# A change to a kernel

A Trainium2 kernel in raw Bass. Each change is traced through the code before it is run; then its result is given, and at the end why.

## The inputs

From the reference program:

~~~python
D_MODEL = 1024
BATCH = 1
SEQ = 512
DEPTH = 2
GRID_W = 64
CTX_LEN = 256
N_MIXERS = 2
N_SSD_LAYERS = (DEPTH + N_MIXERS - 1) // N_MIXERS
N_ATTN_LAYERS = DEPTH // N_MIXERS
EPS = 1e-6
SSD_EXPAND = 2
D_INNER = SSD_EXPAND * D_MODEL
SSD_HEADDIM = 64
SSD_HEADS = D_INNER // SSD_HEADDIM
SSD_GROUPS = 8
SSD_HPG = SSD_HEADS // SSD_GROUPS
D_STATE = 128
CONV_W = 5
SSD_CHUNK = 128
CONV_DIM = D_INNER + 2 * SSD_GROUPS * D_STATE
SSD_IN_DIM = 2 * D_INNER + 2 * SSD_GROUPS * D_STATE + 2 * SSD_HEADS
HEAD_DIM = 64
N_Q_HEADS = D_MODEL // HEAD_DIM
N_KV_HEADS = 4
Q_PER_KV = N_Q_HEADS // N_KV_HEADS
D_ATTN = N_Q_HEADS * HEAD_DIM
QKV_DIM = (N_Q_HEADS + 2 * N_KV_HEADS) * HEAD_DIM
ROPE_AXIS_DIM = HEAD_DIM // 2
ROPE_THETA = 10000.0
Q_BLOCK = 128
N_EXPERTS = 16
D_EXPERT = D_MODEL
EC_CAPACITY = 2
DEPTH_2 = 1
CHUNK = 64
N_MEM = 256
BRANCH_WIDTH = 512
N_BRANCH = 3
LRU_WIDTH = BRANCH_WIDTH
LRU_BLOCKS = 8
LRU_BLOCK = LRU_WIDTH // LRU_BLOCKS
CONV_WIDTH = 4
LRU_C = 8.0
def setup_inputs(seed=0):
    out = dict(first_inputs(seed))
    for name, value in second_inputs(seed + 1).items():
        if name != "x":
            out[name + "_2"] = value
    return out
def setup_inputs(seed=0):
    import zlib
    import numpy as np
    out = dict(_drawn_inputs(seed))
    spreads = {}
    factors = {'attn_q_norm_w': 8.0,
     'attn_k_norm_w': 8.0,
     'lru_b_a_2': 22.642,
     'lru_b_x_2': 8.0,
     'pool_scale_2': 4.909,
     'b_gate_2': 8.0,
     'g_mix_post_2': 3.454,
     'g_mem_pre_2': 4.44,
     'g_mem_kv_2': 2.959,
     'g_mem_post_2': 13.894,
     'g_ffn_pre_2': 11.422,
     'g_ffn_post_2': 22.021}
    for name, (base, spread) in spreads.items():
        noise = np.random.default_rng([zlib.crc32(name.encode()), seed]).standard_normal(out[name].shape)
        drawn = base * np.exp(spread * noise) if base else spread * noise
        out[name] = __import__('jax').numpy.asarray(drawn.astype(out[name].dtype))
    for name, factor in factors.items():
        out[name] = (out[name] * factor).astype(out[name].dtype)
    return out
~~~

## The kernel

This version passes the check below. Parts that the changes do not touch are left out, as marked.

~~~python
import itertools
from contextlib import ExitStack
import numpy as np
import concourse.bass as bass
from concourse import mybir
F32 = mybir.dt.float32
F32R = mybir.dt.float32r
BF16 = mybir.dt.bfloat16
ALU = mybir.AluOpType
ACT = mybir.ActivationFunctionType
AX = mybir.AxisListType
P = 128
# ... lines 13 to 23 left out
G = 8
# ... lines 25 to 66 left out
        first, before = len(self.ends), self.marks
# ... lines 68 to 72 left out
        before, blocks_before, out = self.marks, self.blocks_p, []
# ... lines 74 to 86 left out
        k, ks, cols, _ = blocks[m]
# ... lines 88 to 96 left out
        k, ks, cols, _ = blocks[m]
# ... lines 98 to 162 left out
class Stage:
    def __init__(self, env, base):
        self.env = env
        self.at = base
    def __enter__(self):
        self.es = ExitStack()
        self.bank = self.env.sem_banks[self.env.stage % 2]
# ... lines 170 to 182 left out
    def sem(self, name):
        num = self.bank[self.n]
# ... lines 185 to 204 left out
def carve_r(env, name, at, shape, dtype=F32R):
# ... lines 206 to 217 left out
def flat_rows(ap):
# ... lines 219 to 224 stand in the diff
        total = sum(n for _, n in PARAM_ROWS)
# ... lines 226 to 241 left out
        ps = env.ps
# ... lines 243 to 274 left out
        def _(pe):
            pe.wait_ge(masks, 2)
# ... lines 277 to 282 stand in the diff
                dve.wait_ge(turned, t + 1)
                dve.tensor_copy(env.cols[:, t * P:(t + 1) * P], ps[:, t, 0:P]).then_inc(copied, 1)
# ... lines 285 to 295 left out
def col(env, name, i=0):
    a = env.col_at[name] + i
    return env.cols[:, a:a + 1]
class Modulate:
    def __init__(self, env, st, chunks, banks, keep=()):
        self.env, self.chunks, self.banks, self.keep = env, chunks, banks, keep
# ... lines 302 to 328 left out
    def products(self, pe, i, k):
        env, bank = self.env, self.banks[0]
# ... lines 331 to 336 left out
        for q in range(KD):
            j = 32 * (q % 4)
            mm = pe.matmul(env.ps[j:j + 32, bank, :], self.cond[:, q, :], w[:, q, :], start=q < 4, stop=q >= 4,
                           skip_group_check=True)
# ... lines 341 to 363 left out
    def file(self, dve, i):
        env, (layer, c) = self.env, self.chunks[i]
        q = {0: 0, 1: 1, 3: 2, 4: 3}.get(c // 2)
        dve.wait_ge(self.turned, i + 1)
        if q is not None:
# ... lines 369 to 371 left out
            if q in (1, 3):
                dve.drain()
                a = env.col_at["norm1_w" if q == 1 else "norm2_w"] + layer * KD + 4 * (c % 2)
                dve.scalar_tensor_tensor(dst, dst, 1.0, env.cols[:, a:a + 4].unsqueeze(1).broadcast_to([P, 2, 4]), ALU.add, ALU.mult)
# ... lines 376 to 383 left out
class ModulateFours:
    def __init__(self, env, st, chunks, banks, keep=()):
        self.env, self.chunks, self.banks, self.keep = env, chunks, banks, keep
# ... lines 387 to 416 left out
    def products(self, pe, i, k):
        env, bank = self.env, self.banks[0]
# ... lines 419 to 424 left out
        for q in range(KD):
            j = 32 * (q % 4)
            mm = pe.matmul(env.ps[j:j + 32, bank, :], self.cond[:, q, :], w[:, q, :], start=q < 4, stop=q >= 4,
                           skip_group_check=True)
# ... lines 429 to 434 left out
    def sums(self, pe, b):
# ... lines 436 to 438 left out
        for j in range(4):
            mm = pe.matmul(self.env.ps[32 * j:32 * j + 32, self.banks[1], :], self.pick, self.part[:, j, :], start=True, stop=True,
                           skip_group_check=True)
# ... lines 442 to 454 left out
    def file(self, dve, b):
        env = self.env
        dve.wait_ge(self.turned, b + 1)
        turned = env.ps[:, self.banks[1], :].rearrange("p (k r) -> p r k", r=P)
        for i in range(4):
# ... lines 460 to 465 left out
            if q in (1, 3):
                dve.drain()
                a = env.col_at["norm1_w" if q == 1 else "norm2_w"] + layer * KD + 4 * (c % 2)
                dve.scalar_tensor_tensor(dst, dst, 1.0, env.cols[:, a:a + 4].unsqueeze(1).broadcast_to([P, 2, 4]), ALU.add, ALU.mult)
# ... lines 470 to 477 left out
def prologue(env, base, hT):
    ps, ring = env.ps, env.ring_
# ... lines 480 to 482 left out
    with Stage(env, base) as st:
# ... lines 484 to 503 left out
        def _(pe):
            def turn(n):
# ... lines 506 to 509 left out
                for j in range(o // P, (o + m) // P):
# ... lines 511 to 520 stand in the diff
            for n in range(4, 6):
                turn(n)
# ... lines 523 to 526 left out
            mod.products(pe, 3, at[3])
            mod.sums(pe, 3)
# ... lines 529 to 534 stand in the diff
                act.wait_ge(env.x0_in, 16 * NT)
                act.drain()
# ... lines 537 to 578 left out
def norm_turn(env, base, src, hT, groups, width=D, token_out=None, load=None, keep=None, ssd=False, ahead=(), first=None, tiled=False):
    parts = isinstance(hT, tuple)
    ps, ring = env.ps, env.ring_
    nt = sum(g[1] for g in groups)
    kd = width // P
    with Stage(env, base) as st:
# ... lines 585 to 599 left out
        parted, inverse, high = st.sem("parts_made"), st.sem("rstd_ready"), st.sem("high_parts")
# ... lines 601 to 625 left out
        def _(pool):
            if ssd:
                pool.wait_ge(d_in, 16)
                for i in range(nt):
                    pool.wait_ge(xt_in[i % 2], 16 * (i // 2 + 1))
                    v = xb[:, i % 2, :].rearrange("p (h e) -> p h e", e=HD)
                    pool.tensor_tensor(v, v, dsk.unsqueeze(2).broadcast_to([P, H, HD]), ALU.mult).then_inc(dx, 1)
# ... lines 633 to 637 left out
        def _(act):
# ... lines 639 to 665 left out
            for gi, (_, m, sc, sh) in enumerate(groups):
                for k in range(kd):
# ... lines 668 to 671 left out
                    elif parts:
                        act.wait_ge(turned, n + 1)
                        if n >= 2:
                            act.wait_ge(parted, n - 1)
# ... lines 676 to 684 left out
        def _(dve):
# ... lines 686 to 713 left out
            for gi, (_, m, sc, sh) in enumerate(groups):
                for k in range(kd):
                    if parts:
                        o = groups[gi][0] * P
                        w, hi, lo = whole[:, n % 2, 0:m * P], hT[0][:, k, o:o + m * P], hT[1][:, k, o:o + m * P]
                        if sh:
# ... lines 720 to 722 left out
                            dve.tensor_tensor(lo, w, hi, ALU.subtract).then_inc(parted, 1)
                        else:
                            dve.wait_ge(high, n + 1)
                            dve.scalar_tensor_tensor(lo, ps[:, n % 8, 0:m * P], sc(k), hi, ALU.mult, ALU.subtract).then_inc(parted, 1)
# ... lines 727 to 737 left out
        def _(pe):
# ... lines 739 to 747 left out
            for first, m, _, _ in groups:
                pe.wait_ge(scaled, first - t0 + m)
                for k in range(kd):
                    if n >= 8 and not groups[0][3]:
                        pe.wait_ge(parted, n - 7)
# ... lines 753 to 775 left out
def ssd_project(env, t, base):
    ps, ring, ins = env.ps, env.ring_, env.ins
    nz, nx = DI // HALF, (DI + 2 * G * NS) // HALF
    ft = nx * 4
    with Stage(env, base) as st:
# ... lines 781 to 815 left out
        def _(sp):
# ... lines 817 to 839 left out
            for par in range(2):
                sp.wait_ge(z_out[par], 16 * (nz * NT // 2))
                sp.wait_ge(tm_out[par], 16 * 12)
# ... lines 843 to 848 stand in the diff
                for k in range(KD):
                    mm = products(pe, ps[0:2 * H, 5 - j, 0:w_], (hi[:, k, :], lo[:, k, :]),
# ... lines 851 to 889 left out
            for f in range(ft):
# ... lines 891 to 908 left out
                if n < mod.n:
                    if f % 4 == 1:
                        mod.products(pe, n, at[n])
                    elif f % 16 == 14:
# ... lines 913 to 918 stand in the diff
            ring.cut(pool, blocks, views)
# ... lines 920 to 958 left out
        def _(dve):
# ... lines 960 to 962 left out
            dve.tensor_tensor(r3, r3, env.dtb[:].unsqueeze(1).broadcast_to([P, NT, 2 * H]), ALU.add)
# ... lines 964 to 973 left out
            dve.tensor_tensor(t.a[:], t.dt[:], alog[:].unsqueeze(1).broadcast_to([P, NT, 2 * H]), ALU.mult)
# ... lines 975 to 1005 left out
def ssd_scan(env, t, base):
    ps = env.ps
# ... lines 1008 to 1026 left out
    with Stage(env, base) as st:
# ... lines 1028 to 1079 left out
        def _(pe):
# ... lines 1081 to 1084 left out
            for c in range(NT):
                for d in range(2):
# ... lines 1087 to 1092 stand in the diff
            def front(u):
                if u >= len(full):
                    return
                m, _, i, c, g = units[full[u]]
                for d in range(2):
                    if u >= 1:
                        pe.wait_ge(exp_s, 2 * u + d - 1)
                    pe.matmul(spread_at(u, d), env.ident_b[:], env.mask_b[:, d:d + 1, :].broadcast_to([P, HPG, P]),
                              start=True, stop=False, skip_group_check=True)
                    k = d * G + g
                    pe.matmul(spread_at(u, d), sel[:, k:k + 1].broadcast_to([P, P]), acB[:, c, :], start=False, stop=True,
                              skip_group_check=True).then_inc(bc_s, 1)
# ... lines 1105 to 1141 left out
            for n in range(len(units)):
# ... lines 1143 to 1148 stand in the diff
            act.wait_ge(sums, 1)
# ... lines 1150 to 1189 left out
        def _(pool):
            pool.wait_ge(sums_v, 1)
            hv = lambda x: x.rearrange("p (h e) -> p h e", e=HD)
            def scale_x(m, g0, g1):
# ... lines 1194 to 1198 left out
                sp_ = lambda x: x[:, c, d * H + g0 * HPG:d * H + g1 * HPG].unsqueeze(2).broadcast_to([P, n_h, HD])
# ... lines 1200 to 1207 left out
            for n, (m, d, i, c, g) in enumerate(units):
                yv = t.y[:, c, g * W:(g + 1) * W]
                if skips(n):
# ... lines 1211 to 1214 left out
                    last = pool.tensor_tensor(hv(yv if fresh else dx), hv(xs[:, m % 2, g * W:(g + 1) * W]),
                                              dsk[:, g * HPG:(g + 1) * HPG].unsqueeze(2).broadcast_to([P, HPG, HD]), ALU.mult)
# ... lines 1217 to 1236 left out
        def _(dve):
# ... lines 1238 to 1257 left out
            def weights(u):
# ... lines 1259 to 1265 left out
                dve.tensor_tensor(four(a, P), four(a, P), cb_at(u).unsqueeze(1).broadcast_to([P, HPG, P]), ALU.mult).then_inc(mt_s, 1)
# ... lines 1267 to 1292 left out
def project_add(env, base, X, hT, kd, gate=None, norm=None, load=None, out=None, ahead=None):
    ps, ring = env.ps, env.ring_
    nk = -(-kd // KD)
    with Stage(env, base) as st:
# ... lines 1297 to 1302 left out
        sizes = [min(KD, kd - c * KD) for c in range(nk)]
# ... lines 1304 to 1397 left out
def project_add_turn(env, base, X, hT, kd, norm, parts, gain, ahead, keep=None, memory=None):
    ps, ring = env.ps, env.ring_
    with Stage(env, base) as st:
# ... lines 1401 to 1405 left out
        weighed, summed, kept = st.sem("first_halves_weighed"), st.sem("rows_summed"), st.sem("copy_kept")
        row_squared, row_eps, row_rooted = st.sem("rows_squared"), st.sem("rows_eps_in"), st.sem("rows_rooted")
        scaled, turned, high, parted = st.sem("rows_scaled"), st.sem("turned"), st.sem("high_parts"), st.sem("parts_made")
# ... lines 1409 to 1420 left out
        bank = (lambda k: (4, 5, 6, 7, 0, 1, 4, 5)[k]) if memory is not None else (lambda k: k)
# ... lines 1422 to 1435 left out
        def _(pe):
# ... lines 1437 to 1439 left out
            def keys(f):
                w = cut_parts(main + f)
                pe.wait_ge(weighed, f // 2 + 1)
# ... lines 1443 to 1446 left out
            def values(b):
                w = cut_parts(main + 4 + b)
                for t in range(nm):
                    if b == 0:
                        pe.wait_ge(weighed, t + 3)
# ... lines 1452 to 1456 left out
            def turn(ks):
                pe.wait_ge(scaled, NL)
                for k in ks:
                    if k in (4, 5):
                        pe.wait_ge(keys_out, k - 3)
                    elif k >= 6:
                        pe.wait_ge(parted, k - 5)
                    for j in range(NL):
                        tr = pe.transpose(ps[:, bank(k), j * P:(j + 1) * P], o[:, j, k * P:(k + 1) * P], env.ident[:])
                    tr.then_inc(turned, 1)
            for m in range(main):
                n, q = m // pairs, m % pairs
                hi, lo = cut_parts(m)
                for j in range(NL):
                    for k in (2 * q, 2 * q + 1):
                        mm = products(pe, ps[:, 4 * n + j, :], tuple(x[:, k, j * P:(j + 1) * P] for x in hT),
                                      (hi[:, k % 2, :], lo[:, k % 2, :]), k == 0, k == kd - 1)
# ... lines 1474 to 1485 stand in the diff
            values(0)
# ... lines 1487 to 1492 left out
        def _(act):
# ... lines 1494 to 1508 left out
            def highs(ks):
                for k in ks:
                    act.wait_ge(turned, k + 1)
                    act.activation(parts[0][:, k, :], ps[:, bank(k), :], ACT.Copy, scale=gain(k)).then_inc(high, 1)
# ... lines 1513 to 1550 left out
        def _(dve):
# ... lines 1552 to 1575 left out
            def lows(ks):
                for k in ks:
                    dve.wait_ge(high, k + 1)
                    dve.scalar_tensor_tensor(parts[1][:, k, :], ps[:, bank(k), :], gain(k), parts[0][:, k, :],
                                             ALU.mult, ALU.subtract).then_inc(parted, 1)
            dve.wait_ge(row_in, 16)
            for j in range(NL):
                weigh(0, j).then_inc(weighed, 1)
# ... lines 1584 to 1605 left out
def gate_out(env, base, y, rstd, parts, X, gates, load):
    ps, ring = env.ps, env.ring_
# ... lines 1608 to 1610 left out
    with Stage(env, base) as st:
# ... lines 1612 to 1625 left out
        bank = lambda b: ps[:, 6 + b % 2, :]
# ... lines 1627 to 1641 left out
        def _(pe):
            def turn(p, b):
# ... lines 1644 to 1650 left out
                for k in range(4):
                    a = (4 * b + k) * P
                    tr = pe.transpose(bank(b)[:, k * P:(k + 1) * P], y[:, i, a:a + P], env.ident[:])
                tr.then_inc(turned, 1)
            def product(m, i):
# ... lines 1656 to 1658 left out
                for k in (2 * q, 2 * q + 1):
# ... lines 1660 to 1667 stand in the diff
                    pe.wait_ge(low, 4 * p + b // 2 + 1)
# ... lines 1669 to 1684 left out
        def _(act):
# ... lines 1686 to 1697 left out
            for p, i in enumerate(order):
# ... lines 1699 to 1702 left out
                for b in range(4):
                    act.wait_ge(turned, 4 * p + b + 1)
                    act.activation(quad(parts[i][0], b), bank(b), ACT.Copy).then_inc(high, 1)
# ... lines 1706 to 1710 left out
        def _(dve):
            def lows(p):
                for b in range(4):
                    dve.wait_ge(high, 4 * p + b + 1)
                    hi, lo = (quad(x, b) for x in parts[order[p]])
                    dve.tensor_tensor(lo, bank(b), hi, ALU.subtract).then_inc(low, 1)
# ... lines 1717 to 1754 left out
def dispatch(env, layer, X, nt, start, top):
    ps = env.ps
# ... lines 1757 to 1760 left out
    with Stage(env, nt * D) as st:
# ... lines 1762 to 1804 left out
        def _(pe):
# ... lines 1806 to 1814 left out
            def quarter_logits(u):
                _, bank, col_, m = parts[u]
# ... lines 1817 to 1874 left out
        def _(dve):
# ... lines 1876 to 1888 left out
            def quarters_out(u):
                _, bank, col_, m = parts[u]
                dve.wait_ge(sums, u + 1)
                dve.tensor_copy(quarters[:, u * NL * P:(u * NL + m) * P], ps[:, bank, col_:col_ + m * P]).then_inc(sums_out, 1)
# ... lines 1893 to 1974 left out
def experts_columns(env, layer, X, nt, stream):
    ps, ring = env.ps, env.ring_
# ... lines 1977 to 1979 left out
    S = sum(m for _, m in segs)
    with Stage(env, 0) as st:
# ... lines 1982 to 1995 left out
        used, read = st.sem("inputs_used"), st.sem("outputs_used")
# ... lines 1997 to 2002 left out
        A, G, C, Y, Z, T = range(6)
        half = lambda n: slice(n * HALF, (n + 1) * HALF)
        def released(n):
            e, c = divmod(n, CHUNKS)
            return (used, 2 * e + c // 2 + 1) if c < 4 else (read, 2 * e + c - 3)
# ... lines 2008 to 2051 left out
        def _(pe):
            def groups(bank, n, xs, ws, first, last):
                for i, (x, w) in enumerate(zip(xs, ws)):
                    mm = pe.matmul(ps[i * n:(i + 1) * n, bank, :], x, w, start=first, stop=last, skip_group_check=True)
# ... lines 2056 to 2062 left out
            def inputs(e, c):
# ... lines 2064 to 2067 left out
                def of_latents(i):
                    for k in range(4):
                        x = xg[:, (4 * c + k) * S:(4 * c + k) * S + L]
                        mm = groups((A, G)[i], L, [x] * 2, [w[i][:, k, half(q)] for q in range(2)], (c, k) == (0, 0), (c, k) == (1, 3))
# ... lines 2072 to 2082 left out
                else:
                    if ctx:
                        of_contexts().then_inc(c_s, 1)
# ... lines 2086 to 2091 stand in the diff
                if e:
                    pe.wait_ge(hT_s, e)
# ... lines 2094 to 2113 left out
                for c in range(2):
# ... lines 2115 to 2123 left out
                    pe.wait_ge(hT_s, e + 1)
                    for j in range(4):
# ... lines 2126 to 2131 stand in the diff
                act.wait_ge(turned, e + 1)
# ... lines 2133 to 2140 left out
            for e in range(E):
# ... lines 2142 to 2146 left out
                act.activation(sa, ps[:, A, :], ACT.Silu).then_inc(sa_s, 1)
# ... lines 2148 to 2155 left out
        def _(dve):
            dve.wait_ge(g2_in, a1 * 2)
            for e in range(E):
# ... lines 2159 to 2162 left out
                dve.wait_ge(used, 2 * (e + 1))
# ... lines 2164 to 2175 left out
                dve.scalar_tensor_tensor(y[e % 2], ps[:, Y, :], env.gates[:, e:e + 1], g2, ALU.mult, ALU.mult).then_inc(y_s, 1)
def experts_combined(env, layer, X, stream, hidden, gain, follow, base):
    ps, ring = env.ps, env.ring_
    L = PICK[0]
    with Stage(env, NL * D) as st:
# ... lines 2181 to 2191 left out
        used, read = st.sem("inputs_used"), st.sem("outputs_used")
# ... lines 2193 to 2198 left out
        flipped, high, parted = st.sem("rows_turned"), st.sem("high_parts"), st.sem("parts_made")
        st.at = base
        part = follow(st, parted)
        block = st.block()
        A, G, Y, T = 0, 1, 3, 5
        spare = (2, 4, 7)
        half = lambda n: slice(n * HALF, (n + 1) * HALF)
        def released(n):
            e, c = divmod(n, CHUNKS)
            return (used, 2 * e + c // 2 + 1) if c < 4 else (read, 2 * e + c - 3)
# ... lines 2209 to 2240 left out
        def _(pe):
            def groups(bank, x, ws, first, last):
                for i, w in enumerate(ws):
                    mm = pe.matmul(ps[i * L:(i + 1) * L, bank, :], x, w, start=first, stop=last, skip_group_check=True)
# ... lines 2245 to 2251 left out
            def inputs(e, c):
# ... lines 2253 to 2255 left out
                for i, bank in enumerate((A, G)):
                    w = stream.view(n + i)
                    for k in range(4):
                        x = xg[:, (4 * c + k) * L:(4 * c + k + 1) * L]
                        mm = groups(bank, x, [w[:, k, half(q)] for q in range(2)], (c, k) == (0, 0), (c, k) == (1, 3))
                    if (c, i) == (1, 0):
                        mm.then_inc(a_s, 1)
                mm.then_inc(used, 1)
# ... lines 2264 to 2274 left out
            for e in range(E):
# ... lines 2276 to 2293 left out
                for c in range(2):
# ... lines 2295 to 2299 left out
                    for j in range(4):
                        if last and j != 1:
                            pe.wait_ge(stream.pieces[max(j - 1, 0)], 16)
                        mm = groups(Y, hT[:, j, c * L:(c + 1) * L], [w[:, j, half(n)] for n in range(2)],
                                    (c, j) == (0, 0), (c, j) == (1, 3))
# ... lines 2305 to 2310 stand in the diff
                    tr = pe.transpose(ps[:, k, t * P:(t + 1) * P], xn[:, t, k * P:(k + 1) * P], env.ident[:])
                    if t == NL - 1:
# ... lines 2313 to 2315 left out
        def _(act):
# ... lines 2317 to 2324 left out
            for e in range(E):
                act.wait_ge(a_s, e + 1)
                act.activation(h, ps[:, A, :], ACT.Silu).then_inc(sa_s, 1)
# ... lines 2328 to 2351 left out
        def _(dve):
# ... lines 2353 to 2360 left out
            for e in range(E):
# ... lines 2362 to 2365 left out
                dve.wait_ge(used, 2 * (e + 1))
# ... lines 2367 to 2375 left out
                for n in range(2):
                    out = slice(n * L, (n + 1) * L)
                    last = dve.tensor_tensor(y[rows, n, :], ps[out, Y, :], g2[out, :], ALU.mult)
# ... lines 2379 to 2396 left out
            for k in range(KD):
                dve.wait_ge(high, k + 1)
                dve.scalar_tensor_tensor(hidden[1][:, k, :], ps[:, k, :], gain(k), hidden[0][:, k, :], ALU.mult,
                                         ALU.subtract).then_inc(parted, 1)
# ... lines 2401 to 2419 left out
def project(env, base, jobs, mix=None):
# ... lines 2421 to 2428 left out
def project_in(env, st, jobs, mix=None, parted=None, cut_first=0):
    ps, ring = env.ps, env.ring_
# ... lines 2431 to 2504 left out
    def tensor(pe):
        g = m = 0
        for kd, _, blocks in jobs:
            for ks, cols, groups in blocks:
                pe.wait_ge(ring.low_p, b0 + m + 1)
                hi, lo = (ring.part(x, m, ks, cols) for x in (ring.hi, ring.lo))
                for j, (operands, rows, n, _) in enumerate(groups):
                    if ks.start == 0 and g + j >= 8:
                        pe.wait_ge(left, g + j - 7)
                    for k in range(ks.start, ks.stop):
                        q = k - ks.start
                        if parted is not None and g + j == 0:
                            pe.wait_ge(parted, k + 1)
# ... lines 2518 to 2532 left out
        for kd, _, blocks in jobs:
# ... lines 2534 to 2559 left out
def attend_masked_pairs(env, base, q, k, v, mask, oT, scale):
    ps = env.ps
    n_units, n_pairs = 4 * NL, 4
    with Stage(env, base) as st:
# ... lines 2564 to 2572 left out
        both = lambda n: ps[:, 2 * (n % 2):2 * (n % 2) + 2, 0:keys(n)]
# ... lines 2574 to 2578 left out
        def _(pe):
            def scores(n):
# ... lines 2581 to 2586 left out
                for r in range(2):
                    mm = pe.matmul(both(n)[:, r, :], q[rows[r], p, t * P:(t + 1) * P], k[rows[r], 0:m], start=False, stop=True,
                                   skip_group_check=True)
# ... lines 2590 to 2666 left out
    ps = env.ps
# ... lines 2668 to 2767 left out
def attend_pairs(env, base, pairs, keys, scale, qT, q_parts, kT, k_parts):
    ps = env.ps
    kt = keys // P
    n_units = NL * len(pairs)
    with Stage(env, base) as st:
# ... lines 2773 to 2806 left out
        def _(pe):
            def scores(n):
# ... lines 2809 to 2818 left out
                for c in ((2, 2), (0, 1), (1, 0)):
                    for m, (x, y) in enumerate(((0, 0), (0, 1), (1, 0))):
                        for r in range(2):
# ... lines 2822 to 2824 left out
                            mm = pe.matmul(spot(n, r * keys + a, r * keys + a + w), qs[r][x][:, i], ks[r][y][:, a:a + w],
                                           start=m == 0, stop=m == 2, skip_group_check=True)
# ... lines 2827 to 2838 left out
            def output(n):
# ... lines 2840 to 2846 left out
                for t in range(kt):
                    for r in range(2):
                        b = r * keys + t * P
                        pe.matmul(ps[rows[r], 6 + m % 2, a:a + P], vs[t], pT[:, n % 2, b:b + P], start=t == 0, stop=t == kt - 1,
                                  skip_group_check=True)
                pe.wait_ge(inverse, n + 1)
                for r in range(2):
                    mm = pe.matmul(ps[rows[r], 6 + m % 2, 2 * P + a:3 * P + a], one(n, r, 3).broadcast_to([P, HD]), env.ident[:],
                                   start=True, stop=True, skip_group_check=True)
                if n % 2 == 1:
                    mm.then_inc(outs, 1)
            scores(0)
# ... lines 2859 to 2864 stand in the diff
            output(n_units - 1)
        @block.scalar
# ... lines 2867 to 2933 left out
def project_qkv(env, base, X, mc, q, kv, h, qT, kT, halved):
    ps, ins, ring = env.ps, env.ins, env.ring_
# ... lines 2936 to 2938 left out
    with Stage(env, base) as st:
# ... lines 2940 to 2951 left out
        scaled, flipped, modulated, parted = st.sem("rows_scaled"), st.sem("rows_turned"), st.sem("features_out"), st.sem("parts_made")
# ... lines 2953 to 3014 left out
        def _(pe):
            def turn(n):
# ... lines 3017 to 3023 left out
                for t in range(nt):
                    w = slice(t * P, (t + 1) * P)
                    if src is kv:
                        for r in range(2):
                            tr = pe.matmul(v[r * HD:(r + 1) * HD, w], kv[:, t, j * HD:(j + 1) * HD], env.ident[:], start=True, stop=True,
                                           skip_group_check=True)
# ... lines 3030 to 3032 left out
            def turn_row(i, b):
# ... lines 3034 to 3039 left out
                for k in range(4):
# ... lines 3041 to 3048 stand in the diff
                        turn_row(t + 1, b // 2)
                    pe.wait_ge(parted, 2 * t + b // 2 + 1)
# ... lines 3051 to 3100 left out
        def _(act):
# ... lines 3102 to 3111 left out
            def features_out(i):
                for b in range(2):
                    u, v = 2 * i + b, int(i >= NL)
                    act.wait_ge(flipped, u + 1)
                    if u >= 2:
                        act.wait_ge(parted, u - 1)
# ... lines 3118 to 3174 left out
        def _(dve):
# ... lines 3176 to 3178 left out
            def split(i):
                for b in range(2):
# ... lines 3181 to 3186 left out
                    dve.tensor_tensor(lo, w, hi, ALU.subtract).then_inc(parted, 1)
# ... lines 3188 to 3261 left out
    def __init__(self, env, st, h, chunks, banks, bufs, gs=None):
        ring = env.ring_
        self.env, self.h, self.chunks, self.banks, self.bufs = env, h, chunks, banks, bufs
# ... lines 3265 to 3306 left out
def recurrence(env, base, wg, ua, softplus, gate, yT, h, chunks, vT, v, wi):
    ps, ins = env.ps, env.ins
    with Stage(env, base) as st:
# ... lines 3310 to 3313 left out
        gates = Gates(env, st, h, chunks, (4, 5), 1, gs=env.tri[:].rearrange("p a b -> p (a b)").unsqueeze(1))
# ... lines 3315 to 3324 left out
        def _(pe):
# ... lines 3326 to 3336 left out
                pe.transpose(ps[:, 6, t * HD:(t + 1) * HD], vT[HD:P, t * P:(t + 1) * P], env.ident[HD:P, HD:P])
                tr = pe.transpose(ps[:, 7, t * 8:(t + 1) * 8], vT[0:8, t * P:(t + 1) * P], env.ident[0:8, 0:8])
# ... lines 3339 to 3344 stand in the diff
            for pair in ((0, 1), (2, 3)):
# ... lines 3346 to 3383 left out
def index_masks(env, base, qi, ki, wi, mask, pooled, yT, r, h, chunks):
    ps = env.ps
    heads, chunk, top_k = 8, 64, 128
    with Stage(env, base) as st:
        both = st.sb("scores_and_left_to_pick", [P, 2, 2, LAT])
# ... lines 3389 to 3393 left out
        logit, relu, used = st.sem("logits"), st.sem("relu_done"), st.sem("relu_used")
# ... lines 3395 to 3402 left out
        def _(pe):
            def logits(t):
                for h in range(heads):
# ... lines 3406 to 3408 left out
                    b = slice((h % 2) * 64, (h % 2 + 1) * 64)
# ... lines 3410 to 3415 stand in the diff
            pe.wait_ge(w_in, 16)
# ... lines 3417 to 3422 stand in the diff
                gates.low(pool, u)
        @block.scalar
        def _(act):
            def relus(a, b):
                for n in range(a, b):
                    t = n // heads
                    act.wait_ge(logit, n + 1)
                    if n >= 4:
                        act.wait_ge(used, n - 3)
# ... lines 3432 to 3442 left out
        def _(dve):
            dve.tensor_scalar(w8, wi, heads ** -0.5, None, ALU.mult)
            n = 0
            for t in range(NL):
# ... lines 3447 to 3449 left out
                for h in range(heads):
                    dve.wait_ge(relu, n + 1)
                    if h == 0:
                        dve.tensor_scalar(s, r[:, n % 4, 0:keys], w8[:, t, h:h + 1], None, ALU.mult).then_inc(used, 1)
                    else:
                        dve.scalar_tensor_tensor(s, r[:, n % 4, 0:keys], w8[:, t, h:h + 1], s, ALU.mult, ALU.add).then_inc(used, 1)
# ... lines 3456 to 3473 left out
def merge(env, base, branches, acc, merged, memory):
    ps, ring = env.ps, env.ring_
    with Stage(env, base) as st:
        gs = st.sb("gates", [P, 2, 4, LAT])
        tmp = st.sb("gated", [P, 2, LAT])
        used = st.sem("ups_used")
# ... lines 3480 to 3491 left out
        def _(sp):
            for c in range(6):
                if c >= 2:
                    sp.wait_ge(used, 4 * (c - 1))
# ... lines 3496 to 3521 left out
        def _(pe):
# ... lines 3523 to 3528 left out
            for c in range(6):
# ... lines 3530 to 3532 left out
                if c == 3:
                    pe.wait_ge(used, 8)
                if c in (1, 3):
                    turn_memory(c // 2)
                for f in range(4):
                    if c in (1, 3) and f >= 2:
                        pe.wait_ge(mem_low, 4 * (c // 2) + f + 1)
                    if c >= 2:
                        pe.wait_ge(used, 4 * (c - 2) + f + 1)
# ... lines 3542 to 3547 stand in the diff
                for k in range(4 * a, 4 * a + 4):
# ... lines 3549 to 3555 left out
            for c in range(6):
# ... lines 3557 to 3560 left out
                for f in range(4):
# ... lines 3562 to 3566 left out
                    dve.tensor_tensor(dst, gs[:, c % 2, f, :], ps[:, 4 * (c % 2) + f, :], ALU.mult).then_inc(used, 1)
# ... lines 3568 to 3576 left out
def ffn_hidden(env, base, h, a):
    ps, ring = env.ps, env.ring_
    tiles = FF // P
    sizes = [min(4, tiles - 4 * c) for c in range(-(-tiles // 4))]
    with Stage(env, base) as st:
        sg = st.sb("silu_gate", [P, 4, LAT])
        whole = st.sbr("hidden", [P, 2, LAT], F32)
        act_s, used = st.sem("silu_done"), st.sem("ups_used")
        cuts, m0, b0 = ring.take_cut([[(ALL_K, tile(f), 1) for f in range(m)] for m in sizes for _ in range(2)])
        views = {cuts[0][0] + n: ring.view(cuts[0][0] + n, KD, sizes[n // 2] * P) for n in range(2 * len(sizes))}
# ... lines 3587 to 3591 left out
        def _(pe):
            for c, m in enumerate(sizes):
                for part in range(2):
                    for f in range(m):
                        if c >= 1:
                            pe.wait_ge(*((act_s, 4 * (c - 1) + f + 1) if part == 0 else (used, 4 * (c - 1) + f + 1)))
# ... lines 3598 to 3600 left out
                        for k in range(KD):
# ... lines 3602 to 3607 stand in the diff
            ring.cut_ahead(pool, [(slice(k, k + 2), slice(0, HALF)) for k in range(0, 6, 2)], cuts)
        @block.scalar
        def _(act):
            n = ring.cut_after(act, cuts, views, ring.done_ahead, m0)
            for c, m in enumerate(sizes):
                for f in range(m):
                    act.wait_ge(ring.done, m0 + 8 * c + f + 1)
                    if c >= 1:
                        act.wait_ge(used, 4 * (c - 1) + f + 1)
                    act.activation(sg[:, f, :], ps[:, f, :], ACT.Silu).then_inc(act_s, 1)
# ... lines 3618 to 3621 left out
        def _(dve):
            for c, m in enumerate(sizes):
                for f in range(m):
                    dve.wait_ge(ring.done, m0 + 8 * c + m + f + 1)
                    dve.wait_ge(act_s, 4 * c + f + 1)
                    w, hi, lo = whole[:, f % 2, :], a[0][:, 4 * c + f, :], a[1][:, 4 * c + f, :]
                    dve.tensor_tensor(w, sg[:, f, :], ps[:, 4 + f, :], ALU.mult).then_inc(used, 1)
# ... lines 3629 to 3632 left out
def build(nc, ins, out):
    env = Env()
    env.nc, env.ins, env.out, env.stage, env.col_at = nc, ins, out, 0, {}
    def dram(name, shape):
        return nc.dram_tensor(name, shape, F32).ap()
    env.mod_dram = dram("mod_rows_dram", (2, 2, 6 * D))
    env.gate_dram = dram("gate_dram", (24, P, LAT))
    env.rows_dram = dram("rows_dram", (NL, P, D))
    env.xn_dram = [dram(f"normed_rows{i}", (n, D)) for i, n in enumerate((TOK, LAT))]
    env.sum_dram = [dram(f"summed_rows{i}", (n, D)) for i, n in enumerate((TOK, LAT))]
    env.z_dram = dram("z_dram", (NT, P, DI))
    env.x_dram = dram("x_dram", (NT, P, DI))
    env.b_dram = dram("b_dram", (NT, P, G * NS))
    env.bt_dram = dram("bt_dram", (P, G, TOK))
    env.ct_dram = dram("ct_dram", (P, G, TOK))
    def kview(w, cols):
        return w[:, cols].rearrange("(k p) n -> p k n", p=P)
    with ExitStack() as es:
        sb = lambda name, shape: es.enter_context(nc.sbuf_tensor(name, shape, F32))
        env.tiles, env.area_at = 0, -(-nc.sbuf_base // 32) * 32
        env.area = sb("area", [P, AREA])
        env.ring = sb("ring", [P, SLOTS, SLOT])
        env.parts_at = -(-nc.sbuf_base // 32) * 32
        env.parts = sb("weight_parts", [P, 2, CUTS * CUT])
        env.hi = nc.alloc_sbuf_tensor_at("weights_high", [P, CUTS, CUT], F32R, offset=env.parts_at)
        env.lo = nc.alloc_sbuf_tensor_at("weights_low", [P, CUTS, CUT], F32R, offset=env.parts_at + 4 * CUTS * CUT)
        env.cols = sb("param_columns", [P, 3 * P])
        env.ident, env.ones, env.iota = sb("identity", [P, P]), sb("ones", [P, P]), sb("iota", [P, 16])
        env.picks = es.enter_context(nc.sbuf_tensor("picked_rows", [PICKS, E], mybir.dt.uint32))
        env.gates, env.gates_c = sb("picked_gates", [P, E]), sb("picked_context_gates", [2 * PICK[1], E])
        env.tokens = sb("picked_tokens", [P, E])
        env.spots = es.enter_context(nc.sbuf_tensor("picked_half_rows", [P, E], mybir.dt.uint32))
        env.spots_c = es.enter_context(nc.sbuf_tensor("picked_context_half_rows", [2 * PICK[1], E], mybir.dt.uint32))
        env.ident_b = es.enter_context(nc.sbuf_tensor("identity_bf16", [P, P], BF16))
        env.mask_b = es.enter_context(nc.sbuf_tensor("order_mask", [P, 2, P], BF16))
        env.tri = sb("triangles", [P, 4, P])
        env.cond, env.modc = sb("conditions", [P, KD, 2]), sb("modulation_columns", [P, 4, 2, KD])
        env.dtb, env.zero = sb("dt_bias", [P, 2 * H]), sb("zero", [P, 8])
        env.ps = es.enter_context(nc.psum_tensor("ps", [P, 8, HALF], F32))
        env.landed = [es.enter_context(nc.semaphore(f"slot{i}_landed")) for i in range(SLOTS)]
        env.marks = es.enter_context(nc.semaphore("matmul_marks"))
        env.mod_used, env.mods = es.enter_context(nc.semaphore("mod_chunks_used")), 0
        env.x0_in = es.enter_context(nc.semaphore("first_rows_in"))
        env.cut_sems = [es.enter_context(nc.semaphore(n)) for n in ("low_parts_by_pool", "high_parts_by_marks")]
        env.streamed = [[es.enter_context(nc.semaphore(f"layer{n}_chunk{i}_landed")) for i in range(SLOTS + 2 + 6)] for n in range(2)]
        env.gathered = [es.enter_context(nc.semaphore(f"{n}_rows_gathered")) for n in ("even", "odd")]
        env.added = es.enter_context(nc.semaphore("expert_rows_added"))
        banks = []
        for b in range(2):
            held = ExitStack()
            nums = [held.enter_context(nc.semaphore(f"bank{b}_{i}")).num for i in range(32)]
            banks.append((held, nums))
        env.sem_banks = [nums for _, nums in banks]
        for held, _ in banks:
# ... lines 3687 to 3723 left out
        env.ring_, env.moe_at = Ring(env, chunks), moe_at
        env.ring_.limit = moe_at[0]
        X = carve(env, 0, [P, NT, D])
        env.norm_row = carve(env, AREA - SLOT, [P, D])
# ... lines 3728 to 3735 left out
        env.x0, env.xin = carve(env, b1, [P, NT, D]), [src for _, src in xin]
# ... lines 3737 to 3861 left out
~~~

## The check

Each version is built for the chip and then run in the instruction-level simulator with its race detector on. The run must end, and the outputs must be finite and agree with the reference within bounds. A version can fail by a data race, a semaphore race, a deadlock, NaN or inf, wrong values, a read of memory that it has not written, or a refusal by the build. The simulator fills memory that was never written with NaN and refuses most reads of bytes that still belong to an earlier tile. The race detector takes semaphore waits and drains, with what follows from them, as order. Queue order serves between TensorE's matmuls and transposes, except in the row-tile case below; on another engine it does not order a compute instruction's write after an earlier compute instruction's read, whatever the distance. It also counts as data races, when nothing orders them, two engines on one PSUM bank and 32-partition quadrant, reads included; two matmuls from different row tiles of one tiling mode into one bank and quadrant; and two Pool instructions in which different Q7 cores both read or both write the same 16 partitions, the cores being counted from each operand's start partition. A wait on an engine's compute instruction covers its earlier compute instructions. Most reads of SBUF or PSUM bytes last written under another tensor's name are refused, padding included.

## Change 1, to the kernel above

~~~diff
--- before.py
+++ after.py
@@ -219,6 +219,10 @@
     names = "abcdef"[:len(ap.shape)]
     f = ap if len(ap.shape) == 1 else ap.rearrange(f"{' '.join(names)} -> ({' '.join(names)})")
     return f.rearrange("(r p) -> r p", p=P)
+def keep_busy(pe, env, bank, n):
+    for _ in range(n):
+        pe.matmul(env.ps[:, bank, 2 * P:4 * P], env.ident[:], env.ident[:].unsqueeze(1).broadcast_to([P, 2, P]), start=True, stop=True,
+                  skip_group_check=True)
 def setup(env):
     nc, ins = env.nc, env.ins
     with Stage(env, 0) as st:
@@ -277,6 +281,7 @@
             pe.wait_ge(loaded, 16 * (len(pieces) + 1))
             for t in range(tiles):
                 pe.transpose(ps[:, t, 0:P], rows[:, t, :], env.ident[:]).then_inc(turned, 1)
+            keep_busy(pe, env, 7, 3)
         @block.vector
         def _(dve):
             for t in range(tiles):
@@ -511,10 +516,14 @@
                     a = j * P - o
                     tr = pe.transpose(ps[:, n % 4, a:a + P], x[:, j, k * P:(k + 1) * P], env.ident[:])
                 tr.then_inc(turned, 1)
+            keep_busy(pe, env, 7, 4)
             for i in range(2):
                 mod.products(pe, i, at[i])
+                keep_busy(pe, env, 7, (7, 1)[i])
                 mod.sums(pe, i)
+                keep_busy(pe, env, 7, 1)
                 mod.turn(pe, i)
+            keep_busy(pe, env, 7, 3)
             for n in range(4):
                 turn(n)
             mod.products(pe, 2, at[2])
@@ -529,6 +538,7 @@
             mod.turn(pe, 3)
             for n in range(8, len(groups)):
                 turn(n)
+            keep_busy(pe, env, 7, 9)
         @block.scalar
         def _(act):
             for i in range(NT):
@@ -843,6 +853,7 @@
                 sp.wait_ge(fm_out[par], 16 * 8)
         @block.tensor
         def _(pe):
+            keep_busy(pe, env, 7, 11)
             pe.wait_ge(ring.low_p, b0 + 1)
             hi, lo = (ring.part(x, 0, all_k, slice(0, 2 * H)) for x in (ring.hi, ring.lo))
             for j, (o, w_) in enumerate(two_w):
@@ -913,6 +924,7 @@
                         mod.sums(pe, n // 4)
                     elif f % 16 == 15:
                         mod.turn(pe, n // 4)
+            keep_busy(pe, env, 5, 20)
         @block.gpsimd
         def _(pool):
             mod.prepare(pool)
@@ -1087,6 +1099,7 @@
                     mm = pe.matmul(ps[d * H:(d + 1) * H, 5 + c // 4, c % 4 * P:(c % 4 + 1) * P], t.a[:, c, d * H:(d + 1) * H],
                                    env.tri[:, d, :], start=True, stop=True)
             mm.then_inc(acT_s, 1)
+            keep_busy(pe, env, 7, 9)
             pe.wait_ge(blocked, 1)
             pe.wait_ge(sums_e, 1)
             pe.wait_ge(sums_v, 1)
@@ -1143,6 +1156,7 @@
                 if n in nth:
                     front(nth[n] + 2)
                 back(n)
+            keep_busy(pe, env, 2, 6)
         @block.scalar
         def _(act):
             act.activation(lndt, t.dt[:], ACT.Ln)
@@ -1474,12 +1488,16 @@
                     if q == pairs - 1 or j == NL - 1:
                         mm.then_inc(ring.done, 1)
             if memory is None:
+                pe.wait_ge(weighed, 2)
+                keep_busy(pe, env, 1, 8)
                 for j in range(NL):
                     pe.wait_ge(scaled, j + 1)
                     for k in range(KD):
                         tr = pe.transpose(ps[:, bank(k), j * P:(j + 1) * P], o[:, j, k * P:(k + 1) * P], env.ident[:])
                         if j == NL - 1:
                             tr.then_inc(turned, 1)
+                pe.wait_ge(parted, 1)
+                keep_busy(pe, env, 0, 8)
                 return
             for f in range(4):
                 keys(f)
@@ -1660,8 +1678,10 @@
                     mm = products(pe, ps[:, i, :], tuple(x[:, k, :] for x in parts[i]), (hi[:, k % 2, :], lo[:, k % 2, :]),
                                   k == 0, k == kd - 1)
                 return mm
+            keep_busy(pe, env, 0, 16)
             for b in range(4):
                 turn(0, b)
+            keep_busy(pe, env, 0, 4)
             for p, i in enumerate(order):
                 for b in range(4):
                     turn(p + 1, b)
@@ -2086,6 +2106,7 @@
                     of_latents(0).then_inc(a_s, 1)
                     mm = of_latents(1)
                 mm.then_inc(used, 1)
+            keep_busy(pe, env, Y, 14)
             turn_gathered(0)
             for e in range(E):
                 pe.wait_ge(x_s, 2 * e + 1)
@@ -2126,6 +2147,7 @@
                         mm = groups(Y, L, [hT[:, j, c * L:(c + 1) * L]] * 2, [w[:, j, half(n)] for n in range(2)],
                                     (c, j) == (0, 0), (c, j) == (1, 3))
                     mm.then_inc(read, 1)
+            keep_busy(pe, env, A, 14)
         @block.scalar
         def _(act):
             def gathered_out(e):
@@ -2305,6 +2327,7 @@
                     mm.then_inc(read, 1)
             mix(E // 2 - 1, range(NL))
             pe.wait_ge(summed, 4 * E)
+            keep_busy(pe, env, 7, 6)
             for t in range(NL):
                 pe.wait_ge(scaled, t + 1)
                 for k in range(KD):
@@ -2859,6 +2882,8 @@
             for n in range(n_units):
                 if n + 1 < n_units:
                     scores(n + 1)
+                if n == 0:
+                    keep_busy(pe, env, 7, 7)
                 turn(n)
                 if n >= 1:
                     output(n - 1)
@@ -3041,8 +3066,10 @@
                     a = (4 * b + k) * P
                     tr = pe.transpose(spare(u)[:, k * P:(k + 1) * P], xn[:, i % 2, a:a + P], env.ident[:])
                 tr.then_inc(flipped, 1)
+            keep_busy(pe, env, 0, 15)
             turn_row(0, 0)
             turn_row(0, 1)
+            keep_busy(pe, env, 0, 3)
             for t in range(NT):
                 for b in range(4):
                     if b % 2 == 0:
@@ -3339,6 +3366,7 @@
             tr.then_inc(turned, 1)
             for u in range(3, gates.n):
                 gates.products(pe, u)
+            keep_busy(pe, env, 3, 7)
         @block.scalar
         def _(act):
             gates.highs(act, 0)
@@ -3410,6 +3438,7 @@
                     pe.matmul(ps[:, n % 4, 0:(t + 1) * P], qi[b, h // 2, t * P:(t + 1) * P], ki[b, 0:(t + 1) * P],
                               start=True, stop=True).then_inc(logit, 1)
             for t, units in enumerate(((0, 2), (2, 3), (3, 7), (7, gates.n))):
+                keep_busy(pe, env, 7, (0, 3, 3, 3)[t])
                 logits(t)
                 for u in range(*units):
                     gates.products(pe, u)
@@ -3417,6 +3446,7 @@
             pe.wait_ge(relu, len(order))
             for g in range(4):
                 pe.matmul(ps[:, g, :], wp[:, g, :], pooled[:, g, PAD15:PAD15 + LAT], start=True, stop=True).then_inc(mixed, 1)
+            keep_busy(pe, env, 7, 7)
         @block.gpsimd
         def _(pool):
             for u in range(gates.n):
@@ -3542,6 +3572,8 @@
                     for k in range(4):
                         mm = pe.matmul(ps[:, 4 * (c % 2) + f, :], w[:, k, tile(f)], branches[n][:, k, :], start=k == 0, stop=k == 3)
                     mm.then_inc(ring.done, 1)
+            pe.wait_ge(used, 17)
+            keep_busy(pe, env, 0, 9)
         @block.vector
         def _(dve):
             def lows_of_memory(a):
@@ -3602,6 +3634,7 @@
                             mm = products(pe, ps[:, 4 * part + f, :], (hi[:, k, :], lo[:, k, :]), tuple(x[:, k, :] for x in h),
                                           k == 0, k == KD - 1)
                         mm.then_inc(ring.done, 1)
+            keep_busy(pe, env, 0, 4)
         @block.gpsimd
         def _(pool):
             ring.cut_rest(pool, cuts, views)
~~~

### Trace

1. Hunks in order.
- `keep_busy` is new: `n` fp32 matmuls of `env.ident` into `env.ps[:, bank, 256:512]`, all four quadrants, start and stop set, no semaphore.
- `setup`: bank 7, 3 times after the transposes.
- `prologue`: bank 7, around `products`, `sums` and `turn`, and at the end.
- `ssd_project`: bank 7 first, bank 5 last. `ssd_scan`: bank 7 after `acT_s`, bank 2 last.
- `project_add_turn`: wait `weighed` 2, bank 1; wait `parted` 1, bank 0.
- `gate_out`: bank 0 before and after the first turns.
- `experts_columns`: bank Y=3 first, bank A=0 last. `experts_combined`: bank 7 after `summed`.
- `attend_pairs`: bank 7 at n = 0. `project_qkv`: bank 0 twice.
- `recurrence`: bank 3 last. `index_masks`: bank 7 before `logits` and last.
- `merge`: wait `used` 17, bank 0. `ffn_hidden`: bank 0 last, no wait.

2. Are the operands legal? The stationary is [128,128] fp32 in SBUF. The moving operand is [128,2,128], 256 columns, through a zero step as in the `mask_b` broadcast. The output is 256 fp32, 1 KiB inside one 2 KiB bank. `env.ident` is already read by the transposes of `setup` before the first call there. The results are finite zeros and ones.

3. Can `start=True` spoil a sum? By the Trainium skill's page on PSUM, `first_mm` clears the bits of the whole bank in the written quadrants. So a call must not fall inside an open group of its bank. In `gate_out` bank 0 gets both calls before any `product`. In `experts_columns` Y opens with `(c, j) == (0, 0)` later, and A's last group has closed. The printed calls fall between groups.

4. Does `setup` collide? `dve.tensor_copy(env.cols[:, t*P...], ps[:, t, 0:P])` fills `cols`, 3*P wide, so t is 0, 1, 2. Bank 7 is apart.

5. `prologue`: `turn(n)` uses `n % 4`, banks 0 to 3. The modulation banks are in left-out lines; if one were 7, the copy after `products` would meet the seven fillers. The constructor is not printed.

6. `ssd_project`: the first writes go to `5 - j`, so bank 7 at the head does not meet those. For the tail on bank 5, the feature tiles' banks and their evacuation waits are left out. Bank 5's early reader must be done by then; a later one cannot be judged.

7. `ssd_scan`: acT uses `5 + c // 4`, with NT = 6, banks 5 and 6. Bank 7 is clear of those. The banks of the sums matmuls, read by ACT and DVE until `sums_e` and `sums_v`, are left out, as is what last reads bank 2.

8. `project_add_turn`: main products fill `4*n + j`. DVE runs `weigh(0, j)` for j = 0, 1, 2, 3. `keys(f)` waits `weighed` at `f // 2 + 1` and `values` waits `t + 3`, which agrees with count t+1 freeing bank t. So 2 frees bank 1, and the count reaches 4: no hang. The later transposes to bank 1 are TensorE after TensorE. At the tail, `parted` 1 is DVE's read of `bank(0)` = 0, itself after `high` 1, ACT's read. Both readers of bank 0 are behind the wait.

9. `gate_out`: turns use `6 + b % 2`; ACT and DVE read those two while the four fillers write bank 0. No product has been read out yet. Separate banks settle it.

10. `experts_columns`, last trip e = E-1: ACT's `Silu` reads A after `a_s`. The output matmuls wait `hT_s` at E, and hT is made from that silu through `sa_s`. A's reader is thus before the tail by data, though the middle links are left out.

11. `experts_combined`: `pe.wait_ge(summed, 4 * E)` is 64, and 8 mixes by 4 tiles by 2 halves is 64, so every spare bank is read. The transposes already go to bank 7 after that wait. Next is the filler's own reader: none.

12. `attend_pairs`: `output` uses `6 + m % 2`, first called at n = 1, after the filler at n = 0. The scores and `turn` banks are in `spot` and unseen. Since outputs own 6 and 7 while scores are double-buffered, scores in 7 are unlikely.

13. `project_qkv`: the second call follows `turn_row(0, 0)` and `turn_row(0, 1)`, whose banks `spare(u)` are read by ACT. If `spare` held bank 0 this would race. `spare` is left out; the name suggests banks outside the products'.

14. `recurrence`: transposes use 6 and 7, gates 4 and 5. ACT's `for pair in ((0, 1), (2, 3))` may read bank 3. The tail comes after `gates.products` up to the last u, whose parts need ACT's highs. Whether the last such high follows the read of bank 3 is left out.

15. `index_masks`: logits use `n % 4` and `mixed` 0 to 3, so bank 7 conflicts only if a gate bank is 7, unseen.

16. `merge`: `used` grows by 4 a chunk. After c = 3 it is 16; c = 4, banks 0 to 3, f = 0 makes 17. So the wait covers the last read of bank 0; c = 5 uses 4 to 7. The total is 24, so it is reached.

17. `ffn_hidden`: what orders ACT's last `Silu` of `ps[:, 0, :]` before the four fillers? Printed PE waits in the last chunk reach only `4 * (c - 1) + f + 1`, the chunk before, so they do not. A second path exists: ACT also cuts weights, `n = ring.cut_after(act, ...)`, and the `n` it returns is presumably used in the left-out lines of the loop. PE's last up product needs the last cut. If the cut of block B-1 is made once mark B-CUTS is done, it follows silu 0 when CUTS is at most 2m-1: 7 for m = 4, 3 for m = 2. CUTS, FF and PE's wait at lines 3598 to 3600 are left out. This stays open.

18. Do stage ends order the fillers? They carry no increment of their own; a following stage's wait on a later TensorE matmul or transpose covers them, and so may the left-out end of `Stage`. Not printed.

19. Weighing: no printed line gives a certain fault, and each explicit wait added matches the bank it frees. The riskiest access is bank 0 at the end of `ffn_hidden`; the only closing line in sight is ACT's `ring.cut_after` chain, with the bank 5 and bank 3 tails next. If the version fails, it will be by a PSUM data race there. The forecast leans to a pass.

Verdict before the run: it passes the check (chance of passing: 63 in 100).

### Result

The version failed with a data race.

~~~text
PsumBankConflict: PSUM bank conflict (core 0): PE WRITE(ps) and the earlier Activation READ(ps) both use PSUM bank 0, partitions 0-31, and nothing orders them: the earlier instruction is Activation instruction #2037 and engine PE is only synchronized with Activation instructions through #2036.
Prior Instruction I-25187 : ACT Activation wait:S[ups_used_21]>=17 out=[dt.float32@area_set:[[34848, 128], [1, 512]]] in=[dt.float32@ps_set:[[4096, 128], [1, 512]], 0, 1, 0] func=ActivationFunctionType.Silu  update:S[silu_done_21]++1
Current Instruction I-24931 :  PE Matmult out=[dt.float32@ps_set+256:[[4096, 128], [1, 256]]] in=[dt.float32@identity_set:[[128, 128], [0, 2], [1, 128]], dt.float32@identity_set:[[128, 128], [1, 128]]] start_tensor_calc=True stop_tensor_calc=True tile_size=(128, 128) tile_position=(0, 0) 
~~~

## Trying a fix

Step 17 names this race. ACT's Silu waits `ups_used_21` at 17, so `4 * (c - 1) + f + 1` gives c = 5, f = 0 and bank 0. It raises `act_s` (`silu_done_21`) to 21, which PE never awaits before the tail's `keep_busy` writes columns 256 to 511.

~~~diff
--- before.py
+++ after.py
@@ -3635,4 +3635,5 @@
                                           k == 0, k == KD - 1)
                         mm.then_inc(ring.done, 1)
+            pe.wait_ge(act_s, 4 * (len(sizes) - 1) + 1)
             keep_busy(pe, env, 0, 4)
         @block.gpsimd
~~~

Every earlier chunk has four tiles, so the new wait asks for 21 when the last chunk is c = 5, which is exactly its first `Silu` and the last reader of bank 0. PE has already issued every product that ACT and DVE need, so no hang follows. Later increments come from ACT in order. The remaining risk is a fault in a stage after this one that this message hid; most filler sites appear to run earlier. Chance of passing: 91 in 100.

The patched version passed the check.

The run confirms that one wait orders PE's filler after ACT's read of bank 0, and no second fault appeared; the patched version was not run on a chip. The patch cures the fault, keeps all four fillers, and gives up only their freedom to run before that silu has finished. The forecast's view that most filler sites run earlier rests on left-out lines. No other printed place needs the same repair.

## Why change 1 failed

The deciding rule is in the check's text, and the Trainium skill's PSUM page agrees: a TensorE write and a ScalarE read in one bank and quadrant must be ordered. If they overlap on a chip, `PSUM_COLLISION` is raised and the read mostly returns wrong data. Whether the timing makes them meet was not run. Before the change PE wrote nothing to bank 0 in this stage after the last gate products.

The trace in hindsight. Step 17 went wrong at "A second path exists". It named the right pair and showed that the printed PE waits stop at the chunk before. It then set against this a path through `n = ring.cut_after(act, cuts, views, ring.done_ahead, m0)`, in which a later ACT cut, needed by PE's last product, would sit behind silu 0 of the last chunk. The later cuts and the mark arithmetic ("7 for m = 4") were conjecture, and the message refutes the chain.

Step 19 let this unproved chain outweigh a gap visible in print. The printed code offered a contrast: `merge` got `pe.wait_ge(used, 17)` and `project_add_turn` got `weighed` and `parted` waits before their fillers, as steps 8 and 16 counted correctly. The `ffn_hidden` filler got none. The other open places, such as the bank 5 and bank 3 tails, are unchanged in the patched version, which passed the check.

To carry over. When an extra TensorE write to a PSUM bank is appended after a loop, find the last access to that bank and quadrant by each other engine, in the final trip or an earlier one, and require an order from it to the write. A TensorE wait that reaches the value it posts gives this; so does a wait on a later compute instruction of that engine, or a chain of waits through another engine, if each link is shown. Waits inside the loop may cover only the trip before.
